# A change to a kernel

A Trainium2 kernel in raw Bass for eight cores. Each change is traced through the code before it is run; then its result is given, and at the end why.

## The inputs

From the reference program:

~~~python
D_MODEL = 1024
BATCH = 16
SEQ = 2048
DEPTH = 2
HEAD_DIM = 64
ROPE_THETA = 10000.0
BLOCK = 128
NORM_EPS = 1e-6
NEG_INF = -1e30
DA_HEADS = D_MODEL // (2 * HEAD_DIM)
DA_QK = DA_HEADS * 2 * HEAD_DIM
DA_V = DA_HEADS * 2 * HEAD_DIM
WINDOW = 128
SW_HEADS = D_MODEL // HEAD_DIM
SW_KV_HEADS = 4
SW_GROUP = SW_HEADS // SW_KV_HEADS
FFN_HIDDEN = ((8 * D_MODEL // 3 + 255) // 256) * 256
N_A = DEPTH // 2
N_B = DEPTH - N_A
def setup_inputs(seed: int = 0) -> dict:
    key = jax.random.key(seed)
    ks = jax.random.split(key, 24)
    f32 = jnp.float32
    def w(k, shape, fan_in):
        return jax.random.normal(k, shape, f32) * (fan_in ** -0.5)
    def gain(k, shape):
        return 1.0 + 0.02 * jax.random.normal(k, shape, f32)
    x = jax.random.normal(ks[0], (BATCH, SEQ, D_MODEL), f32)
    offset = jax.random.randint(ks[1], (BATCH, 1), 0, 4096, dtype=jnp.int32)
    positions = jnp.arange(SEQ, dtype=jnp.int32)[None, :] + offset
    return {
        'x': x,
        'positions': positions,
        'attn_norm': gain(ks[2], (DEPTH, D_MODEL)),
        'ffn_norm': gain(ks[3], (DEPTH, D_MODEL)),
        'w_gate_up': w(ks[4], (DEPTH, D_MODEL, 2 * FFN_HIDDEN), D_MODEL),
        'w_down': w(ks[5], (DEPTH, FFN_HIDDEN, D_MODEL), FFN_HIDDEN),
        'da_w_qkv': w(ks[6], (N_A, D_MODEL, 2 * DA_QK + DA_V), D_MODEL),
        'da_q_norm': gain(ks[7], (N_A, 2, HEAD_DIM)),
        'da_k_norm': gain(ks[8], (N_A, 2, HEAD_DIM)),
        'da_lambda': 0.1 * jax.random.normal(ks[9], (N_A, 4, HEAD_DIM), f32),
        'da_subln': gain(ks[10], (N_A, 2 * HEAD_DIM)),
        'da_w_o': w(ks[11], (N_A, DA_V, D_MODEL), DA_V),
        'kv_norm': gain(ks[12], (D_MODEL,)),
        'w_kv': w(ks[13], (D_MODEL, 2 * SW_KV_HEADS * HEAD_DIM), D_MODEL),
        'k_norm': gain(ks[14], (HEAD_DIM,)),
        'sw_w_q': w(ks[15], (N_B, D_MODEL, SW_HEADS * HEAD_DIM), D_MODEL),
        'sw_q_norm': gain(ks[16], (N_B, HEAD_DIM)),
        'sw_sinks': 0.5 * jax.random.normal(ks[17], (N_B, SW_HEADS), f32),
        'sw_w_o': w(ks[18], (N_B, SW_HEADS * HEAD_DIM, D_MODEL), SW_HEADS * HEAD_DIM),
    }
~~~

## The kernel

This version passes the check below. Parts that the changes do not touch are left out, as marked.

~~~python
import math
from contextlib import ExitStack
import numpy as np
import concourse.bass as bass
import concourse.mybir as mybir
from concourse.bass_utils import run_bass_kernel_spmd
F32 = mybir.dt.float32
BF16 = mybir.dt.bfloat16
I32 = mybir.dt.int32
ALU = mybir.AluOpType
AF = mybir.ActivationFunctionType
AX = mybir.AxisListType
D = 1024
S_LEN = 2048
NSEQ = 2
T = 512
NST = 4
NMT = S_LEN // T
NT = NSEQ * NMT
HID = 2816
NHC = 22
NDN = 11
EPS = 1e-6
NRING = 5
NX = 12
NSTG = 4
LAMBDA_INIT = 0.8 - 0.6 * math.exp(-0.3 * 0)
P_AN0, P_AN1, P_FN0, P_FN1, P_KVN = 0, 8, 16, 24, 32
P_QN0, P_KN0, P_SUB, P_KN1, P_QN1 = 40, 41, 42, 43, 44
P_SINK = 45
P_LAM = 61
P_INVF = 61 + 256
NPC = P_INVF + 1
C_ID, C_MCUR, C_MPREV, C_BONES, C_OMEAN, C_RPERM = 0, 128, 256, 384, 512, 640
NCC = 768
SLABS = ["qk%d" % n for n in range(8)] + ["v0_%d_%d" % (hf, q) for hf in range(2) for q in range(2)]
SLABS += ["wo0_%d" % n for n in range(4)] + ["gu0_%d" % i for i in range(NHC)] + ["dn0_%d" % k for k in range(NDN)]
SLABS += ["k1"] + ["q1_%d" % n for n in range(4)] + ["v1"] + ["wo1_%d" % n for n in range(4)]
SLABS += ["gu1_%d" % i for i in range(NHC)] + ["dn1_%d" % k for k in range(NDN)]
NSLAB = len(SLABS)
SLAB_ID = {s: i for i, s in enumerate(SLABS)}
def layers(s):
    return s < NT, s >= 1
def job_order(s):
    l0, l1 = layers(s)
    a = [(0, j) for j in range(16 if s == 0 else 8)] if l0 else []
    b = [(1, j) for j in range(10)] if l1 else []
    if l0 and l1:
        out = a[:4] + b[:5] + a[4:5] + b[5:8] + a[5:6] + b[8:] + a[6:]
    else:
        out = a + b
    return out, [(2, j) for j in range(8, 16)] if s + 1 < NT else []
NZ = [len(job_order(s)[0]) for s in range(NT + 1)]
JOBS = [job_order(s)[0] + job_order(s)[1] for s in range(NT + 1)]
JB = [sum(len(j) for j in JOBS[:s]) for s in range(NT + 2)]
def job_tile(s, k):
    return s + (0, -1, 1)[JOBS[s][k][0]]
def raw_banks():
    bank, before, held = [], [], {}
    for s in range(NT + 1):
        for k in range(len(JOBS[s])):
            n = JB[s] + k
            b = (0, 1, 2, 4)[n % 4] if k < NZ[s] else n % 2
            bank.append(b)
            before.append(held.get(b))
            held[b] = n
    return bank, before
RAW, RAW_BEFORE = raw_banks()
def n_values(s):
    l0, l1 = layers(s)
    return (4 if l1 else 0) + (8 if l0 else 0)
VB = [sum(n_values(q) for q in range(s)) for s in range(NT + 2)]
def swa_units(mt):
    units = []
    for st in range(NST):
        blks = [(st * 128, st, C_MPREV)] if 4 * mt + st > 0 else []
        blks.append((128 + st * 128, st + 1, C_MCUR))
        for g in range(2):
            for bi, blk in enumerate(blks):
                units.append((st, g, bi == 0, bi == len(blks) - 1) + blk)
    return units
def att_steps(u):
    return [(h, j) for h in range(8) for j in range(4 * (u % NMT) + 4)]
def prob_bases():
    bw, ba, n = [], [], 0
    for s in range(NT + 1):
        l0, l1 = layers(s)
        bw.append(n)
        n += len(swa_units((s - 1) % NMT)) if l1 else 0
        ba.append(n)
        n += len(att_steps(s)) if l0 else 0
    return bw, ba
PBW, PBA = prob_bases()
def norm_order():
    order = [(0, 0)]
    for s in range(NT + 1):
        l0, l1 = layers(s)
        order += [(3, s - 1)] if l1 else []
        if l0:
            order += [(1, s)] + ([(0, s + 1)] if s + 1 < NT else []) + [(2, s)]
    return {k: i for i, k in enumerate(order)}
def mask_counts():
    out, n = [], 0
    for s in range(NT + 1):
        l0, l1 = layers(s)
        for _ in swa_units((s - 1) % NMT) if l1 else []:
            n += 1
            out.append((n, True))
        for h, j in att_steps(s) if l0 else []:
            diag = j >= 4 * (s % NMT)
            n += int(diag)
            out.append((n, diag))
    return out
MASKED = mask_counts()
NORD = norm_order()
COST = {"raw": 0.87, "bon": 0.22, "rot": 0.22, "sS": 0.22, "sAV": 0.48, "S": 0.22, "AV": 0.48, "t1": 0.35, "t0": 0.35, "ss": 0.22,
        "wo1": 0.87, "g1": 0.87, "u1": 0.87, "wo0": 1.73, "dn1": 2.4, "dn0": 2.4, "nm": 0.7, "g0": 1.73, "u0": 1.73}
def cost(it):
    if it[0] == "gap":
        return it[1]
    if it[0] == "vv":
        return 0.87
    return COST.get(it[0], 0.0)
def weave(a, b):
    ta, tb = sum(map(cost, a)) or 1.0, sum(map(cost, b)) or 1.0
    out, i, j, ca, cb = [], 0, 0, 0.0, 0.0
    while i < len(a) or j < len(b):
        if j == len(b) or (i < len(a) and ca / ta <= cb / tb):
            ca += cost(a[i])
            out.append(a[i])
            i += 1
        else:
            cb += cost(b[j])
            out.append(b[j])
            j += 1
    return [it for it in out if it[0] != "gap"]
def norm_items(k, done_with_sums):
    return done_with_sums + [("rst", k)] + [("nm", k, c) for c in range(8)]
def z_items(s):
    l0, l1 = layers(s)
    n = NZ[s]
    vals = ([("vv", 0, st, 0) for st in range(NST)] if l1 else []) + ([("vv", 1, v, hf) for v in range(8) for hf in range(2)] if l0 else [])
    out = []
    chunks = [("nm", 2, c) for c in range(8)]
    if l1 and not l0:
        out += [("ss", 2, 7), ("rst", 2)] + chunks
    for k in range(n + 3):
        if k < n:
            out += [("raw", k, 0), ("raw", k, 1)]
        if 0 <= k - 1 < n:
            out.append(("bon", k - 1))
        if l0 and l1:
            if k == 0:
                out += [("ss", 2, 7), ("rst", 2)]
            if 1 <= k < 4:
                out += chunks[3 * k - 3:3 * k]
        if k >= n and vals:
            out.append(vals.pop(0))
        if 0 <= k - 3 < n:
            out.append(("rot", k - 3))
        if k >= n and vals:
            out.append(vals.pop(0))
    units = []
    if l1:
        nu = len(swa_units((s - 1) % NMT))
        for k in range(nu + 2):
            if k < nu:
                units.append(("sS", k, 0))
            if 0 <= k - 1 < nu:
                units.append(("smk", k - 1))
            if k >= 2:
                units.append(("sAV", k - 2))
            if k < nu:
                units.append(("sS", k, 1))
    return out + weave(units, vals) + ([("halo",)] if l1 else [])
def x_items(s):
    l0, l1 = layers(s)
    att, dense, up = [], [], []
    if l0:
        steps = att_steps(s)
        for k in range(len(steps) + 2):
            if k < len(steps):
                att.append(("S", k, 0))
            if 0 <= k - 1 < len(steps) and steps[k - 1][1] >= 4 * (s % NMT):
                att.append(("mk", k - 1))
            if k >= 2:
                h, j = steps[k - 2]
                if j == 0 and h > 0:
                    att.append(("gap", 0.8))
                att.append(("AV", k - 2))
                if j == 1 and h % 2 == 0 and h > 0:
                    att.append(("tail", h // 2 - 1))
            if k < len(steps):
                att.append(("S", k, 1))
    if l1:
        dense += [("gap", 1.0)] + [("t1", st) for st in range(NST)]
        for o in range(8):
            dense.append(("wo1", o, 0))
            if o > 0:
                dense.append(("ss", 3, o - 1))
            dense += [("wo1", o, 1), ("sq", 3, o)]
        dense += norm_items(3, [("gap", 1.0), ("ss", 3, 7), ("gap", 2.0)])
        for i in range(NHC):
            up += [("g1", i, 0), ("g1", i, 1), ("u1", i, 0), ("u1", i, 1)]
    n = att.index(("S", 18, 0)) if l0 and l1 and s % NMT < NMT - 1 else 0
    return weave(att[:n], dense if n else []) + weave(att[n:], up if n else dense + up)
def y_items(s):
    l0, l1 = layers(s)
    nxt = s + 1 < NT
    a, b = [], []
    if l1:
        for o in range(8):
            b += [("dn1", o, 0), ("dn1", o, 1), ("xo", o)]
            if o < 4 and l0:
                b.append(("xr", 4 + o))
    if l0:
        if not l1:
            a += [("xr", 4 + o) for o in range(4)]
        a += [("gap", 6.0), ("tail", 3), ("gap", 5.0)] + [("t0", st) for st in range(NST)] + [("gap", 1.0)]
        for o in range(8):
            a.append(("wo0", o))
            if o > 0:
                a.append(("ss", 1, o - 1))
            a.append(("sq", 1, o))
        a += [("gap", 1.0)] + norm_items(1, [("ss", 1, 7)]) + [("gap", 1.0)]
        if nxt:
            a[a.index(("t0", 3)) + 1:a.index(("t0", 3)) + 1] = [("pos",)] + [("xs", c) for c in range(4)]
    out = weave(a, b)
    if not l0:
        return out
    early = []
    for i in range(NHC):
        early.append(("g0", i))
        if nxt:
            if i == 0:
                early += [("xl", c) for c in range(4)]
            if i < 6:
                early += [("tab", 3 * i + q) for q in range(3)]
            if 3 <= i < 7:
                early += [("sq", 0, 2 * (i - 3)), ("sq", 0, 2 * (i - 3) + 1)]
        early.append(("u0", i))
        if nxt:
            if 3 <= i < 7:
                early += [("ss", 0, 2 * (i - 3)), ("ss", 0, 2 * (i - 3) + 1)]
            if i == 6:
                early.append(("rst", 0))
            if 7 <= i < 11:
                early += [("nm", 0, 2 * (i - 7)), ("nm", 0, 2 * (i - 7) + 1)]
        if i == 10:
            out += early
            early = []
    late = early
    for o in range(8):
        late.append(("dn0", o, 0))
        if o > 0:
            late.append(("ss", 2, o - 1))
        late += [("dn0", o, 1), ("sq", 2, o)]
    keys = []
    for k in range(NZ[s], len(JOBS[s])):
        keys += [("raw", k, 0), ("raw", k, 1), ("gap", 2.0), ("bon", k), ("gap", 6.0), ("rot", k), ("gap", 1.5)]
    return out + weave(keys, late)
PROLOGUE = [("xl", c) for c in range(4)] + [("xs", c) for c in range(4)] + [("pos",)] + [("tab", k) for k in range(18)]
for _c in range(8):
    PROLOGUE += [("sq", 0, _c), ("ss", 0, _c)]
PROLOGUE += [("cast", 0), ("cast", 1), ("rst", 0)] + [("nm", 0, c) for c in range(8)] + [("cast", n) for n in range(2, NRING)]
ITEMS = [z_items(s) + x_items(s) + y_items(s) for s in range(NT + 1)]
def item_slabs(s, it):
    kind = it[0]
    if kind == "raw":
        l, j = JOBS[s][it[1]]
        if l == 1:
            return [(s, "k1" if j < 2 else "q1_%d" % ((j - 2) // 2))]
        return [(s + l // 2, "qk%d" % (j // 2))]
    if kind == "vv":
        return [(s, "v1" if it[1] == 0 else "v0_%d_%d" % (it[2] // 4, it[3]))]
    if kind in ("wo0", "wo1"):
        return [(s, "%s_%d" % (kind, it[1] // 2))]
    if kind in ("g0", "u0", "g1", "u1"):
        return [(s, "gu%s_%d" % (kind[1], it[1]))]
    if kind in ("dn0", "dn1"):
        b = it[1] * NHC + it[2] * 11
        return [(s, "%s_%d" % (kind, k)) for k in range(b // 16, (b + 10) // 16 + 1)]
    return []
def load_order():
    order = []
    for s in range(NT + 1):
        for it in ITEMS[s]:
            order += [k for k in item_slabs(s, it) if k not in order[-400:]]
    return order
LOADS = load_order()
LOAD_ID = {k: n for n, k in enumerate(LOADS)}
CASTS = [name for s, name in LOADS if s == (0 if name in SLABS[:SLAB_ID["k1"]] else 1)]
CAST_ID = {name: m for m, name in enumerate(CASTS)}
FIRST_L1 = SLAB_ID["k1"]
def is_cast(n):
    s, name = LOADS[n]
    return s == (0 if SLAB_ID[name] < FIRST_L1 else 1)
# ... lines 298 to 300 left out
        for i, it in enumerate(ITEMS[s]):
# ... lines 302 to 311 left out
CAST_AT = cast_places()
SLAB_GAIN = {"k1": P_KVN, "v1": P_KVN}
SLAB_GAIN.update(("q1_%d" % n, P_AN1) for n in range(4))
def build_program():
# ... lines 316 to 318 left out
    dr["x"] = nc.dram_tensor("x", [NT, 128, 8, T], F32, kind="ExternalInput").ap()
    dr["pos"] = nc.dram_tensor("pos", [NSEQ, S_LEN], I32, kind="ExternalInput").ap()
    dr["w"] = nc.dram_tensor("w", [NSLAB, 128, 2048], F32, kind="ExternalInput").ap()
    dr["params"] = nc.dram_tensor("params", [128, NPC], F32, kind="ExternalInput").ap()
    dr["consts"] = nc.dram_tensor("consts", [128, NCC], F32, kind="ExternalInput").ap()
    out_d = nc.dram_tensor("out", [NT, 128, 8, T], F32, kind="ExternalOutput").ap()
    wscr = nc.dram_tensor("wscr", [NSLAB, 128, 2048], BF16).ap()
    def sb(name, shape, dt):
        return es.enter_context(nc.sbuf_tensor(name, shape, dt))
    def sem(name):
        return es.enter_context(nc.semaphore(name))
# ... lines 330 to 340 left out
    PT = [sb("PT%d" % i, [128, 1024], BF16) for i in range(3)]
# ... lines 342 to 348 left out
    t1 = [sb("t1_%d" % i, [128, T], F32) for i in range(2)]
# ... lines 350 to 353 left out
    sqn = [sb("sqn%d" % i, [128, T], BF16) for i in range(2)]
    rn = sb("rn", [128, T], F32)
# ... lines 356 to 360 left out
    prm = sb("prm", [128, NPC], F32)
    epsb = sb("epsb", [128, 1], F32)
# ... lines 363 to 366 left out
    ps = es.enter_context(nc.psum_tensor("ps", [128, 8 * 512], F32))
# ... lines 368 to 379 left out
    p_ss, p_raw, p_bon, p_rot, p_v, p_sc, p_av = sem("p_ss"), sem("p_raw"), sem("p_bon"), sem("p_rot"), sem("p_v"), sem("p_sc"), sem("p_av")
# ... lines 381 to 386 left out
    a_sin, a_sq, a_ln, a_rst, a_qsq, a_qln, a_qrs = sem("a_sin"), sem("a_sq"), sem("a_ln"), sem("a_rst"), sem("a_qsq"), sem("a_qln"), sem("a_qrs")
    a_v, a_p, a_oln, a_ors, a_par, a_cw = sem("a_v"), sem("a_p"), sem("a_oln"), sem("a_ors"), sem("a_par"), sem("a_cw")
# ... lines 389 to 391 left out
    d_h = [sem("d_h%d" % k) for k in range(4)]
# ... lines 393 to 398 left out
    def bank(b, c0=0, n=512):
        return ps[:, b * 512 + c0: b * 512 + c0 + n]
    def cc(off, n=128):
        return cbf[:, off:off + n]
    def slab_view(n, stride):
        return ring[n % NRING][:].rearrange("p (kc n) -> p kc n", n=stride)
    def xc(t, c):
        return xb[:, (8 * t + c) % NX, :]
    def x_loads(t, c):
        return sum(1 for q in range(t + 1) for k in range(8) if (8 * q + k) % NX == (8 * t + c) % NX)
    def x_ready(t, c):
        return x_in[(8 * t + c) % NX], 16 * x_loads(t, c)
    def x_free(t, c):
        n = x_loads(t, c) - 1
        return (x_out[(8 * t + c) % NX], 16 * n) if n else None
# ... lines 414 to 446 left out
    def rot_bank(s, k):
        return 5 + (JB[s] + k) % 2 if k < NZ[s] else 2
    def rope_done(n):
        return (d_rope, (n + 1) // 2), (g_rope, n // 2)
    def rot_free(n):
        return (d_rope, (n + 1) // 2) if n % 2 else (d_t2, n)
    def rope_row(s, k):
        l, j = JOBS[s][k]
        if l == 1:
            return K1T[:, j, 128:640] if j < 2 else q1T[:, j - 2, :]
        tok0 = (job_tile(s, k) % NMT) * T
        return hC[:, j, :] if j < 8 else KT0[:, j - 8, tok0:tok0 + T]
    def halo_count(t):
        return 2 * (t - t // NMT)
    def pe_program(pe):
        arrived = set()
        def weights(s, name):
            n = LOAD_ID[(s, name)]
            if n not in arrived:
                arrived.add(n)
                if is_cast(n):
                    pe.wait_ge(a_cw, CAST_ID[name] + 1)
                    pe.wait_ge(d_cw, CAST_ID[name] + 1)
                else:
                    pe.wait_ge(ring_in[n % NRING], in_value[n])
            return n
        def project(s, name, colo, act, b, kcs=range(8), h_in=None):
            sv = slab_view(weights(s, name), 256)
            for kc in kcs:
                if h_in:
                    pe.wait_ge(h_in[0], h_in[1] + kc + 1)
                mm = pe.matmul(bank(b), lhsT=sv[:, kc, colo:colo + 128], rhs=act[:, kc, :], start=(kc == 0), stop=(kc == 7))
            return mm
        def stats(t, k, c):
            n = 8 * NORD[(k, t)] + c
            pe.wait_ge(a_sq, n + 1)
            b = {0: 2, 1: 4, 2: 7, 3: 7}[k]
            pe.matmul(bank(b), lhsT=cc(C_OMEAN), rhs=sqn[n % 2][:], start=(c == 0), stop=(c == 7)).then_inc(p_ss, 1)
        def raw(s, k, half):
            n = JB[s] + k
            l, j = JOBS[s][k]
            b = RAW[n]
            if half == 0:
                if RAW_BEFORE[n] is not None:
                    pe.wait_ge(d_qn, RAW_BEFORE[n] + 1)
                if k < 4 and s > 0:
                    if b == 4:
                        pe.wait_ge(d_res[0], 16 * s - 1)
                    elif b == 2:
                        pe.wait_ge(*rot_free(JB[s]))
                if k == NZ[s] and s > 0:
                    pe.wait_ge(d_res[1], 16 * s)
                if l != 1 and (k == 0 or k == NZ[s]):
                    pe.wait_ge(d_h[0], 8 * (job_tile(s, k) + 1))
            kcs = range(4 * half, 4 * half + 4)
            if l != 1:
                mm = project(s + l // 2, "qk%d" % (j // 2), (j % 2) * 128, hA, b, kcs)
            elif j < 2:
                mm = project(s, "k1", j * 128, hB, b, kcs, h_in=(d_h[2], 8 * (s - 1)) if j == 0 else None)
            else:
                mm = project(s, "q1_%d" % ((j - 2) // 2), (j % 2) * 128, hB, b, kcs)
            if half:
                mm.then_inc(p_raw, 1)
        def bones(s, k):
            n = JB[s] + k
            pe.wait_ge(a_qsq, n + 1)
            if n >= 1:
                pe.wait_ge(a_qln, n)
            pe.matmul(bank(3), lhsT=cc(C_BONES), rhs=sqj[n % 2][:], start=True, stop=True).then_inc(p_bon, 1)
        def rotate(s, k):
            n = JB[s] + k
            pe.wait_ge(d_qn, n + 1)
            b = rot_bank(s, k)
            if k >= NZ[s]:
                if n >= 1:
                    pe.wait_ge(*rot_free(n))
            elif n >= 2:
                pe.wait_ge(*rot_free(n - 1))
                if k < 2 and b == 5 and s > 0:
                    pe.wait_ge(d_res[0], 16 * s)
            pe.matmul(bank(b), lhsT=cc(C_RPERM), rhs=qnb[n % 3][:], start=True, stop=True).then_inc(p_rot, 1)
        def values(s, l0, i, half):
            v = i + (4 if l0 and s >= 1 else 0)
            b = (7, 0, 1)[v % 3]
            if half == 0:
                if v >= 3:
                    pe.wait_ge(a_v, VB[s] + v - 2)
                elif v > 0:
                    last = max(n for n in range(JB[s], JB[s] + NZ[s]) if RAW[n] == b)
# ... lines 536 to 566 left out
        def window_values(s, ui):
# ... lines 568 to 571 left out
            if ui == 0:
                pe.wait_ge(a_v, VB[s] + 4)
                pe.wait_ge(d_qn, JB[s] + NZ[s])
            for half in range(2):
                for i in range(4):
# ... lines 577 to 584 left out
        def scores(u, k, half):
            mt = u % NMT
            h, j = att_steps(u)[k]
            step = PBA[u] + k
            st0 = max(0, j - 4 * mt)
            N = (NST - st0) * 128
            if k == 0 and half == 0:
                for w in rope_done(JB[u] + NZ[u]):
                    pe.wait_ge(*w)
            if step > 0:
                pe.wait_ge(a_p, 2 * step - 1 + half)
            p0 = 64 * half
            pe.matmul(bank(5 + half, 0, N), lhsT=KT0[p0:p0 + 64, h, j * 128:(j + 1) * 128], rhs=hC[p0:p0 + 64, h, st0 * 128:T],
                      start=True, stop=True, tile_position=(p0, 0)).then_inc(p_sc, 1)
        def attend(u, k):
            mt = u % NMT
            h, j = att_steps(u)[k]
            step = PBA[u] + k
            st0 = max(0, j - 4 * mt)
            pt = PT[step % 3]
            if MASKED[step][1]:
                pe.wait_ge(d_mask, MASKED[step][0])
            elif k + 2 >= len(att_steps(u)):
                pe.wait_ge(a_p, 2 * step + 2)
            if k == 0:
                pe.wait_ge(a_v, VB[u + 1])
                if u == 2:
                    pe.wait_ge(g_init, 5)
                if u > 0:
                    pe.wait_ge(d_ob1, 12 * u)
            for b in range(3):
                if j == 0 and h > 0:
                    pe.wait_ge(d_av, 3 * (8 * u + h - 1) + b + 1)
                groups = [(st, b) for st in range(st0, 3)] if b < 2 else [(3, 0), (3, 1)]
                for st, c in groups:
                    p0 = c * 512 + (st - st0) * 128
                    q = st if b < 2 else c
                    mm = pe.matmul(bank(2 + b, q * 129, 129), lhsT=pt[:, p0:p0 + 128], rhs=V0[:, j, h, 0:129],
                                   start=(j == 0 and q == 0), stop=(j == 4 * mt + st), skip_group_check=True)
            mm.then_inc(p_av, 1)
        def transposes(t, l, st):
            if l == 0:
                pe.wait_ge(d_ob, 8 * t + 8)
                b = 5 + st % 2
            else:
                pe.wait_ge(d_ob1, 12 * t + 3 * st + 3)
                b = st % 2
                if st < 2:
                    pe.wait_ge(a_v, VB[t + 2])
            if st >= 2:
                pe.wait_ge(a_tr[l], 4 * t + st - 1)
# ... lines 636 to 639 left out
        def out_proj(s, l, o, kcs):
            t = s - l
            if o == 0 and kcs[0] == 0:
                pe.wait_ge(a_tr[l], 4 * t + 4)
            if o >= 2 and kcs[0] == 0:
                pe.wait_ge(d_res[l], 16 * t + o - 1)
            mm = project(s, "wo%d_%d" % (l, o // 2), (o % 2) * 128, hB, (2 if l == 0 else 0) + o % 2, kcs)
            if kcs[-1] == 7:
                mm.then_inc(p_wo[l], 1)
        def gate_up0(u, i, up):
            n = NHC * u + i
            if i >= 2:
                if up:
                    pe.wait_ge(d_hid[0], n - 1)
                else:
                    pe.wait_ge(a_sg[0], n - 1)
            elif up and i == 1 and u > 0:
                pe.wait_ge(d_res[1], 16 * u)
            mm = project(u, "gu0_%d" % i, 128 * up, hC, 4 + 2 * (i % 2) + up, h_in=(d_h[1], 8 * u) if i == 0 and not up else None)
            mm.then_inc(p_u[0] if up else p_g[0], 1)
        def gate_up1(s, i, up, half):
            t = s - 1
            q = 2 * i + up
            if half == 0 and q >= 3:
                if (q - 3) % 2:
                    pe.wait_ge(d_hid[1], NHC * t + (q - 3) // 2 + 1)
                else:
                    pe.wait_ge(d_sg1, NHC * t + (q - 3) // 2 + 1)
            mm = project(s, "gu1_%d" % i, 128 * up, hA, (0, 1, 7)[q % 3], range(4 * half, 4 * half + 4),
                         h_in=(d_h[3], 8 * t) if q == 0 else None)
            if half:
                mm.then_inc(p_u[1] if up else p_g[1], 1)
        def down(s, l, o, half):
            t = s - l
# ... lines 674 to 727 left out
        for it in PROLOGUE:
            if it[0] == "ss":
                stats(0, 0, it[2])
        for s in range(NT + 1):
            zs = len(z_items(s))
            for n, it in enumerate(ITEMS[s]):
                if it[0] == "ss":
                    k = it[1]
                    t = {0: s + 1, 1: s, 2: s - 1 if n < zs else s, 3: s - 1}[k]
# ... lines 737 to 739 left out
    def act_program(act):
        def square(t, k, c):
            n = 8 * NORD[(k, t)] + c
            if k == 0:
                if c < 4:
                    act.wait_ge(*x_ready(t, c))
                    src = xc(t, c)
                else:
                    act.wait_ge(st_in[c - 4], 16 * (t + 1))
                    src = stage[:, c - 4, :]
            else:
                l = 0 if k < 3 else 1
                act.wait_ge(d_res[l], 16 * t + (8 if k == 2 else 0) + c + 1)
                src = xc(t, c)
            if n >= 2:
                act.wait_ge(p_ss, n - 1)
            act.activation(out=sqn[n % 2][:], in_=src, func=AF.Square).then_inc(a_sq, 1)
        def recip_root(t, k):
            m = NORD[(k, t)]
            b = {0: 2, 1: 4, 2: 7, 3: 7}[k]
            act.wait_ge(p_ss, 8 * m + 8)
            if k == 0 and t > 0:
                act.wait_ge(d_h[1], 8 * t)
            act.activation(out=rn[:], in_=bank(b), func=AF.Ln, bias=epsb[:, 0:1], scale=1.0).then_inc(a_ln, 1)
            act.wait_ge(a_ln, m + 1)
            act.activation(out=rn[:], in_=rn[:], func=AF.Exp, scale=-0.5).then_inc(a_rst, 1)
        def job_square(n):
            act.wait_ge(p_raw, n + 1)
            act.activation(out=sqj[n % 2][:], in_=bank(RAW[n]), func=AF.Square).then_inc(a_qsq, 1)
        def job_root(n):
            r = rj[n % 2]
            act.wait_ge(p_bon, n + 1)
            if n >= 2:
                act.wait_ge(d_qn, n - 1)
            act.activation(out=r[:], in_=bank(3), func=AF.Ln, bias=epsb[:, 0:1], scale=1.0).then_inc(a_qln, 1)
            act.wait_ge(a_qln, n + 1)
            act.activation(out=r[:], in_=r[:], func=AF.Exp, scale=-0.5).then_inc(a_qrs, 1)
        def values(s, l0, i):
            v = i + (4 if l0 and s >= 1 else 0)
            b = (7, 0, 1)[v % 3]
            act.wait_ge(p_v, VB[s] + v + 1)
            if l0:
                j, hf = 4 * (s % NMT) + i % 4, i // 4
                act.activation(out=V0[:, j, 4 * hf:4 * hf + 4, 0:128], in_=bank(b).rearrange("p (h e) -> p h e", h=4), func=AF.Copy).then_inc(a_v, 1)
            else:
                if i == 0 and (s - 1) % NMT > 0:
                    act.wait_ge(g_halo, halo_count(s - 1))
                act.activation(out=V1[:, 1 + i, :, 0:64], in_=bank(b, 0, 256).rearrange("p (g d) -> p g d", g=4), func=AF.Copy).then_inc(a_v, 1)
        def probs(step, half, N):
            act.wait_ge(p_sc, 2 * step + half + 1)
            if step >= 3 and half == 0:
                act.wait_ge(p_av, step - 2)
            act.activation(out=PT[step % 3][:, 512 * half:512 * half + N], in_=bank(5 + half, 0, N), func=AF.Exp, scale=0.125).then_inc(a_p, 1)
        def tail(u, k):
            n = 4 * u + k
            r = ssq[n % 2]
            act.wait_ge(d_ssq, 2 * n + 2)
            act.activation(out=r[:], in_=r[:], func=AF.Ln, bias=eps128[:, 0:1], scale=1.0).then_inc(a_oln, 1)
            act.wait_ge(a_oln, n + 1)
            act.activation(out=r[:], in_=r[:], func=AF.Exp, scale=-0.5).then_inc(a_ors, 1)
        def transposed(t, l, st):
            act.wait_ge(p_tr[l], 4 * t + st + 1)
            dst = hB[:, :, st * 128:(st + 1) * 128]
            src = bank((5 if l == 0 else 0) + st % 2).bitcast(BF16).rearrange("p (c t) -> p c t", c=8)
            if l == 0:
                act.activation(out=dst, in_=src, func=AF.Copy, scale=subg[:, 0:1]).then_inc(a_tr[0], 1)
            else:
                act.activation(out=dst, in_=src, func=AF.Copy).then_inc(a_tr[1], 1)
        def gate0(u, i):
            n = NHC * u + i
            act.wait_ge(p_g[0], n + 1)
            if i >= 2:
                act.wait_ge(d_hid[0], n - 1)
            act.activation(out=sgb[:, i % 2, :], in_=bank(4 + 2 * (i % 2)), func=AF.Silu).then_inc(a_sg[0], 1)
        def gate1(t, i):
            n = NHC * t + i
            act.wait_ge(p_g[1], n + 1)
            if i >= 2:
                act.wait_ge(d_hid[1], n - 1)
            act.activation(out=gate[i % 2][:], in_=bank((0, 1, 7)[(2 * i) % 3]), func=AF.Tanh, scale=0.5).then_inc(a_sg[1], 1)
        def table(t, k):
            if k == 9 or k == 17:
                act.wait_ge(d_tab, 18 * t + k + 1)
                dst = sinT if k == 9 else cosT
                act.activation(out=dst[t % 2][:], in_=t2[0][:], func=AF.Sin, scale=float(2 * np.pi)).then_inc(a_sin, 1)
        def cast(n):
            m, name = CAST_ID[LOADS[n][1]], LOADS[n][1]
# ... lines 827 to 837 left out
            else:
                act.activation(out=ring[n % NRING][:, 0:1024].rearrange("p (a n) -> p a n", a=2), in_=wst[m % NSTG][:, 0:2, :],
                               func=AF.Copy).then_inc(a_cw, 1)
        act.wait_ge(d_par, 2)
        act.activation(out=lam2[:], in_=lam2[:], func=AF.Exp).then_inc(a_par, 1)
        act.activation(out=esink[:], in_=prm[:, P_SINK:P_SINK + 16], func=AF.Exp).then_inc(a_par, 1)
        act.wait_ge(g_init, 4)
        act.wait_ge(d_par, 5)
        for it in PROLOGUE:
# ... lines 847 to 889 left out
    def dve_program(dve):
        def table(t, k):
# ... lines 892 to 898 left out
            if k == 1:
                dve.tensor_scalar(out=ta[:], in0=ta[:], scalar1=prm[:, P_INVF:P_INVF + 1], scalar2=float(1.0 / (2 * np.pi)),
                                  op0=ALU.mult, op1=ALU.mult).then_inc(d_tab, 1)
                return
            q, i = divmod(k - 2, 8)
            dst = (sinT if q == 0 else cosT)[t % 2]
            if i == 0:
                if q == 1:
# ... lines 907 to 910 left out
            elif i == 2:
                dve.tensor_copy(out=dst[:], in_=ti).then_inc(d_tab, 1)
            elif i == 3 or i == 5:
                dve.tensor_tensor(out=tb[:], in0=tb[:], in1=dst[:], op=ALU.subtract).then_inc(d_tab, 1)
            elif i == 4:
                dve.tensor_single_scalar(out=dst[:], in_=tb[:], scalar=0.5, op=ALU.is_gt).then_inc(d_tab, 1)
            elif i == 6:
                dve.tensor_single_scalar(out=dst[:], in_=tb[:], scalar=-0.5, op=ALU.is_lt).then_inc(d_tab, 1)
            else:
                dve.tensor_tensor(out=tb[:], in0=tb[:], in1=dst[:], op=ALU.add).then_inc(d_tab, 1)
        def norm(t, k, c):
            if c == 0:
                dve.wait_ge(a_rst, NORD[(k, t)] + 1)
            dst = {0: hA, 1: hC, 2: hB, 3: hA}[k]
            src = stage[:, c - 4, :] if k == 0 and c >= 4 else xc(t, c)
            if k == 2:
                dve.tensor_tensor(out=dst[:, c, :], in0=src, in1=rn[:], op=ALU.mult).then_inc(d_h[k], 1)
                return
            gcol = {0: P_AN0, 1: P_FN0, 3: P_FN1}[k]
            dve.scalar_tensor_tensor(out=dst[:, c, :], in0=src, scalar=prm[:, gcol + c:gcol + c + 1], in1=rn[:],
                                     op0=ALU.mult, op1=ALU.mult).then_inc(d_h[k], 1)
        def job_norm(s, k):
            n = JB[s] + k
            l, j = JOBS[s][k]
            gcol = (P_QN0 if j < 8 else P_KN0) if l != 1 else (P_KN1 if j < 2 else P_QN1)
            dve.wait_ge(a_qrs, n + 1)
            if n >= 3:
                dve.wait_ge(p_rot, n - 2)
                dve.wait_ge(g_t1, n - 2)
            dve.scalar_tensor_tensor(out=qnb[n % 3][:], in0=bank(RAW[n]), scalar=prm[:, gcol:gcol + 1], in1=rj[n % 2][:],
                                     op0=ALU.mult, op1=ALU.mult).then_inc(d_qn, 1)
        def job_rope(s, k):
            n = JB[s] + k
            l, j = JOBS[s][k]
            dve.wait_ge(p_rot, n + 1)
            rb = bank(rot_bank(s, k))
            if n % 2 and n >= 2:
                dve.wait_ge(g_rope, n // 2)
            dve.tensor_tensor(out=t2[1][:] if n % 2 else rb, in0=rb, in1=sinT[job_tile(s, k) % 2][:], op=ALU.mult).then_inc(d_t2, 1)
            if n % 2 == 0:
                if l == 1 and j < 2 and (s - 1) % NMT > 0:
                    dve.wait_ge(g_halo, halo_count(s - 1))
                dve.wait_ge(g_t1, n + 1)
                dve.wait_ge(d_t2, n + 1)
                dve.tensor_tensor(out=rope_row(s, k), in0=t1[0][:], in1=rb, op=ALU.add).then_inc(d_rope, 1)
        def window_out(t, st, b):
            n = 12 * t + 3 * st + b
# ... lines 958 to 967 left out
            dve.tensor_tensor(out=dst, in0=ov[:, :, 0:64], in1=dn[:, 0:nh].unsqueeze(2).to_broadcast([128, nh, 64]),
                              op=ALU.mult).then_inc(d_ob1, 1)
        def window_values(s, ui):
            st, g, first, last = swa_units((s - 1) % NMT)[ui][:4]
            if last:
                dve.wait_ge(p_av, PBW[s] + ui + 1)
                if g == 0:
                    window_out(s - 1, st, 0)
                else:
                    window_out(s - 1, st, 1)
                    window_out(s - 1, st, 2)
        def mask(step, moff, nq):
            pt = PT[step % 3][:].rearrange("p (c q n) -> p c q n", c=2, n=128)[:, :, 0:nq, :]
            dve.wait_ge(a_p, 2 * step + 2)
            dve.tensor_tensor(out=pt, in0=pt, in1=cc(moff).unsqueeze(1).unsqueeze(1).to_broadcast([128, 2, nq, 128]),
                              op=ALU.mult).then_inc(d_mask, 1)
        psa = ps[:, 2 * 512:4 * 512].rearrange("p (c n) -> p c n", c=2)[:, :, 0:387].rearrange("p c (s e) -> p c s e", e=129)
        psb = bank(4, 0, 258).rearrange("p (c e) -> p c e", e=129)
        def head_out(u, k):
# ... lines 987 to 997 left out
            dve.tensor_tensor(out=o[:, 0:3, :], in0=psa[:, 0, :, 0:128], in1=r[:, 0, 0:3].unsqueeze(2).to_broadcast([128, 3, 128]),
                              op=ALU.mult).then_inc(d_av, 1)
            if n >= 1:
                dve.wait_ge(d_ssq, n)
            dve.tensor_tensor(out=et[:, 0:3, :], in0=psa[:, 1, :, 0:128], in1=r[:, 1, 0:3].unsqueeze(2).to_broadcast([128, 3, 128]),
                              op=ALU.mult).then_inc(d_av, 1)
            dve.tensor_scalar(out=o[:, 3, :], in0=psb[:, 0, 0:128], scalar1=r[:, 0, 3:4], scalar2=None, op0=ALU.mult).then_inc(d_eo, 1)
            dve.tensor_scalar(out=et[:, 3, :], in0=psb[:, 1, 0:128], scalar1=r[:, 1, 3:4], scalar2=None, op0=ALU.mult).then_inc(d_av, 1)
            dve.wait_ge(d_av, 3 * n + 3)
            dve.wait_ge(d_eo, 2 * n + 1)
            dve.scalar_tensor_tensor(out=o, in0=et, scalar=neglam[:, 0:1], in1=o, op0=ALU.mult, op1=ALU.add).then_inc(d_eo, 1)
            dve.wait_ge(d_eo, 2 * n + 2)
            dve.tensor_tensor(out=et, in0=o, in1=o, op=ALU.mult).then_inc(d_sq, 1)
            dve.wait_ge(d_sq, n + 1)
            if n >= 4:
                dve.wait_ge(d_ob, n - 3)
            dve.tensor_reduce(out=ssq[(n // 2) % 2][:, n % 2, :], in_=et, axis=AX.X, op=ALU.add).then_inc(d_ssq, 1)
        def tail(u, k):
            m = 4 * u + k
            dve.wait_ge(a_ors, m + 1)
            if k == 0 and u > 0:
                dve.wait_ge(p_tr[1], 4 * u)
            for i in range(2):
                n = 2 * m + i
                h = 2 * k + i
                dve.tensor_tensor(out=ob[:, :, h * 128:(h + 1) * 128], in0=eo[n % 3],
                                  in1=ssq[m % 2][:, i, :].unsqueeze(2).to_broadcast([128, 4, 128]), op=ALU.mult).then_inc(d_ob, 1)
        def residual(t, l, part, o):
            if l == 0 and part == 0:
                dve.wait_ge(*x_ready(t, o))
            dve.wait_ge((p_dn if part else p_wo)[l], 8 * t + o + 1)
            b = ((2, 0), (4, 7))[part][l] + (o % 2 if l == 0 or part == 0 else -7 * (o % 2))
            dve.tensor_tensor(out=xc(t, o), in0=xc(t, o), in1=bank(b), op=ALU.add).then_inc(d_res[l], 1)
        def gate1(t, i):
            n = NHC * t + i
            dve.wait_ge(a_sg[1], n + 1)
            dve.scalar_tensor_tensor(out=gate[i % 2][:], in0=gate[i % 2][:], scalar=1.0, in1=bank((0, 1, 7)[(2 * i) % 3]),
                                     op0=ALU.add, op1=ALU.mult).then_inc(d_sg1, 1)
        def up1(t, i):
            n = NHC * t + i
            dve.wait_ge(p_u[1], n + 1)
            dve.wait_ge(d_sg1, n + 1)
            dve.scalar_tensor_tensor(out=hid[:, i, :], in0=gate[i % 2][:], scalar=0.5, in1=bank((0, 1, 7)[(2 * i + 1) % 3]),
                                     op0=ALU.mult, op1=ALU.mult).then_inc(d_hid[1], 1)
        def up0(u, i):
            n = NHC * u + i
            dve.wait_ge(p_u[0], n + 1)
            dve.wait_ge(a_sg[0], n + 1)
            dve.tensor_tensor(out=hid[:, i, :], in0=sgb[:, i % 2, :], in1=bank(5 + 2 * (i % 2)), op=ALU.mult).then_inc(d_hid[0], 1)
        def cast(n):
            m, name = CAST_ID[LOADS[n][1]], LOADS[n][1]
# ... lines 1049 to 1054 left out
            if name in SLAB_GAIN:
                g = SLAB_GAIN[name] + 4
                dve.tensor_tensor(out=dst.rearrange("p (a k n) -> p a k n", a=2, k=2), in0=src.rearrange("p a (k n) -> p a k n", k=2),
                                  in1=prm[:, g:g + 4].rearrange("p (a k) -> p a k", a=2).unsqueeze(3).to_broadcast([128, 2, 2, 256]),
                                  op=ALU.mult).then_inc(d_cw, 1)
            else:
                dve.tensor_copy(out=dst.rearrange("p (a n) -> p a n", a=2), in_=src).then_inc(d_cw, 1)
        lamv = prm[:, P_LAM:P_LAM + 256].rearrange("p (a b d) -> p a b d", a=2, b=2)
        dve.wait_ge(prm_in, 16)
        dve.tensor_tensor(out=lamw, in0=lamv[:, :, 0, :], in1=lamv[:, :, 1, :], op=ALU.mult).then_inc(d_par, 1)
        dve.wait_ge(d_par, 1)
        dve.tensor_reduce(out=lam2[:], in_=lamw, axis=AX.X, op=ALU.add).then_inc(d_par, 1)
# ... lines 1067 to 1070 left out
        dve.tensor_scalar(out=subg[:], in0=prm[:, P_SUB:P_SUB + 1], scalar1=(1.0 - LAMBDA_INIT) * math.sqrt(128.0), scalar2=None,
                          op0=ALU.mult).then_inc(d_par, 1)
        dve.wait_ge(d_par, 4)
        dve.wait_ge(a_par, 2)
        for it in PROLOGUE:
# ... lines 1076 to 1120 left out
    def pool_program(pool):
        def job_cos(s, k):
            n = JB[s] + k
            l, j = JOBS[s][k]
            pool.wait_ge(d_qn, n + 1)
            if n >= 2:
                pool.wait_ge(*((g_rope, n // 2) if n % 2 else (d_rope, n // 2)))
            pool.tensor_tensor(out=t1[n % 2][:], in0=qnb[n % 3][:], in1=cosT[job_tile(s, k) % 2][:], op=ALU.mult).then_inc(g_t1, 1)
        def job_sum(s, k):
            n = JB[s] + k
            if n % 2:
                pool.wait_ge(d_t2, n + 1)
                pool.wait_ge(g_t1, n + 1)
                pool.tensor_tensor(out=rope_row(s, k), in0=t1[1][:], in1=t2[1][:], op=ALU.add).then_inc(g_rope, 1)
        def halo(t):
            if t % NMT < NMT - 1:
                pool.wait_ge(p_av, PBW[t + 1] + len(swa_units(t % NMT)))
                pool.tensor_copy(out=K1T[:, :, 0:128], in_=K1T[:, :, 512:640]).then_inc(g_halo, 1)
                pool.tensor_copy(out=V1[:, 0, :, 0:64], in_=V1[:, 4, :, 0:64]).then_inc(g_halo, 1)
        def x_in_place(t, c):
            if x_free(t, c):
                pool.wait_ge(*x_free(t, c))
            pool.dma_start(out=xc(t, c), in_=dr["x"][t][:, c, :]).then_inc(x_in[(8 * t + c) % NX], 16)
        def x_staged(t, i):
            if t > 0:
                pool.wait_ge(p_tr[0], 4 * t)
            pool.dma_start(out=stage[:, i, :], in_=dr["x"][t][:, 4 + i, :]).then_inc(st_in[i], 16)
        def positions(t):
            if t > 0:
                pool.wait_ge(d_ob, 8 * t)
            q, m = divmod(t, NMT)
            ti = t1[1][:].bitcast(I32)
            pool.dma_start(out=ti, in_=dr["pos"][q:q + 1, m * T:(m + 1) * T].partition_broadcast(128)).then_inc(pos_in, 16)
        def store(t, o):
            pool.wait_ge(d_res[1], 16 * t + 8 + o + 1)
            pool.dma_start(out=out_d[t][:, o, :], in_=xc(t, o)).then_inc(x_out[(8 * t + o) % NX], 16)
        pool.dma_start(out=cbf[:], in_=dr["consts"]).then_inc(cbf_in, 16)
        pool.memset(epsb[:], EPS).then_inc(g_init, 1)
        pool.memset(eps128[:], 128.0 * EPS).then_inc(g_init, 1)
        pool.memset(V0[:, 0:8, :, 128:130], 1.0).then_inc(g_init, 1)
        pool.memset(V1[:, :, :, 64:66], 1.0).then_inc(g_init, 1)
        for it in PROLOGUE:
# ... lines 1163 to 1198 left out
    def sp_program(sp):
        sp.dma_start(out=prm[:], in_=dr["params"]).then_inc(prm_in, 16)
        def stage_weights(m):
            if m < NSLAB:
                if m >= NSTG:
                    sp.wait_ge(a_cw, m - NSTG + 1)
                    sp.wait_ge(d_cw, m - NSTG + 1)
                sp.dma_start(out=wst[m % NSTG], in_=dr["w"][SLAB_ID[CASTS[m]]].rearrange("p (a n) -> p a n", a=4)).then_inc(w_in[m % NSTG], 16)
# ... lines 1207 to 1236 left out
def host_pack(inputs):
    f = np.float32
    prm = np.zeros((128, NPC), f)
    def pc(v):
        return np.ascontiguousarray(np.asarray(v, f).reshape(8, 128).T)
# ... lines 1242 to 1249 left out
    prm[:, P_KN1] = np.tile(np.asarray(inputs["k_norm"], f), 2)
    prm[:, P_QN1] = np.tile(np.asarray(inputs["sw_q_norm"], f)[0], 2)
# ... lines 1252 to 1254 left out
    prm[:, P_INVF] = np.tile(inv, 4)
# ... lines 1256 to 1262 left out
    R = np.zeros((128, 128), f)
# ... lines 1264 to 1272 left out
    def cols(w):
        n = w.shape[1] // 256
        return w.reshape(8, 128, n, 256).transpose(2, 1, 0, 3).reshape(n, 128, 2048)
# ... lines 1276 to 1291 left out
def pack_x(x):
    return np.ascontiguousarray(x.reshape(NT, T, 8, 128).transpose(0, 3, 2, 1))
def unpack_out(o):
    return o.reshape(NT, 128, 8, T).transpose(0, 3, 2, 1).reshape(NSEQ, S_LEN, D)
_PROG = {}
# ... lines 1297 to 1302 left out
    prm, c = host_pack(inputs)
# ... lines 1304 to 1318 left out
~~~

## The check

Each version is built for the chip and then run in the instruction-level simulator with its race detector on. The run must end, and the outputs must be finite and agree with the reference within bounds. A version can fail by a data race, a semaphore race, a deadlock, NaN or inf, wrong values, a read of memory that it has not written, or a refusal by the build. The simulator fills memory that was never written with NaN and refuses most reads of bytes that still belong to an earlier tile. The race detector takes semaphore waits and drains, with what follows from them, as order. Queue order serves between TensorE's matmuls and transposes, except in the row-tile case below; on another engine it does not order a compute instruction's write after an earlier compute instruction's read, whatever the distance. It also counts as data races, when nothing orders them, two engines on one PSUM bank and 32-partition quadrant, reads included; two matmuls from different row tiles of one tiling mode into one bank and quadrant; and two Pool instructions in which different Q7 cores both read or both write the same 16 partitions, the cores being counted from each operand's start partition. A wait on an engine's compute instruction covers its earlier compute instructions. Most reads of SBUF or PSUM bytes last written under another tensor's name are refused, padding included.

## Change 1, to the kernel above

~~~diff
--- before.py
+++ after.py
@@ -46,7 +46,7 @@
     a = [(0, j) for j in range(16 if s == 0 else 8)] if l0 else []
     b = [(1, j) for j in range(10)] if l1 else []
     if l0 and l1:
-        out = a[:4] + b[:5] + a[4:5] + b[5:8] + a[5:6] + b[8:] + a[6:]
+        out = a[:5] + b[:5] + a[5:6] + b[5:8] + a[6:7] + b[8:] + a[7:]
     else:
         out = a + b
     return out, [(2, j) for j in range(8, 16)] if s + 1 < NT else []
@@ -60,12 +60,13 @@
     for s in range(NT + 1):
         for k in range(len(JOBS[s])):
             n = JB[s] + k
-            b = (0, 1, 2, 4)[n % 4] if k < NZ[s] else n % 2
+            b = (0, 1, 4, 2)[k % 4] if k < NZ[s] else n % 2
             bank.append(b)
             before.append(held.get(b))
             held[b] = n
     return bank, before
 RAW, RAW_BEFORE = raw_banks()
+STAT = (2, 1, 7, 7)
 def n_values(s):
     l0, l1 = layers(s)
     return (4 if l1 else 0) + (8 if l0 else 0)
@@ -136,6 +137,8 @@
     return [it for it in out if it[0] != "gap"]
 def norm_items(k, done_with_sums):
     return done_with_sums + [("rst", k)] + [("nm", k, c) for c in range(8)]
+def late_values(s):
+    return [("vv", 1, v, hf) for v in (6, 7) for hf in range(2)] if all(layers(s)) else []
 def z_items(s):
     l0, l1 = layers(s)
     n = NZ[s]
@@ -160,6 +163,8 @@
             out.append(("rot", k - 3))
         if k >= n and vals:
             out.append(vals.pop(0))
+    late = len(late_values(s))
+    out, vals = out + vals[:3], vals[3:len(vals) - late]
     units = []
     if l1:
         nu = len(swa_units((s - 1) % NMT))
@@ -192,18 +197,23 @@
                     att.append(("tail", h // 2 - 1))
             if k < len(steps):
                 att.append(("S", k, 1))
+            if k < 2:
+                att += late_values(s)[2 * k:2 * k + 2]
     if l1:
-        dense += [("gap", 1.0)] + [("t1", st) for st in range(NST)]
+        dense += [("gap", 1.0)] + [("t1", st) for st in range(NST)] + [("gap", 2.0)]
         for o in range(8):
             dense.append(("wo1", o, 0))
             if o > 0:
                 dense.append(("ss", 3, o - 1))
             dense += [("wo1", o, 1), ("sq", 3, o)]
-        dense += norm_items(3, [("gap", 1.0), ("ss", 3, 7), ("gap", 2.0)])
+        dense += norm_items(3, [("gap", 2.5), ("ss", 3, 7), ("gap", 2.0)])
         for i in range(NHC):
             up += [("g1", i, 0), ("g1", i, 1), ("u1", i, 0), ("u1", i, 1)]
     n = att.index(("S", 18, 0)) if l0 and l1 and s % NMT < NMT - 1 else 0
-    return weave(att[:n], dense if n else []) + weave(att[n:], up if n else dense + up)
+    m = 1 + max((att.index(it) for it in late_values(s)), default=-1)
+    if n:
+        return att[:m] + weave(att[m:n], dense) + weave(att[n:], up)
+    return att[:m] + weave(att[m:], dense + up)
 def y_items(s):
     l0, l1 = layers(s)
     nxt = s + 1 < NT
@@ -216,13 +226,13 @@
     if l0:
         if not l1:
             a += [("xr", 4 + o) for o in range(4)]
-        a += [("gap", 6.0), ("tail", 3), ("gap", 5.0)] + [("t0", st) for st in range(NST)] + [("gap", 1.0)]
+        a += [("gap", 6.0), ("tail", 3), ("gap", 5.0)] + [("t0", st) for st in range(NST)] + [("gap", 4.0)]
         for o in range(8):
             a.append(("wo0", o))
             if o > 0:
                 a.append(("ss", 1, o - 1))
             a.append(("sq", 1, o))
-        a += [("gap", 1.0)] + norm_items(1, [("ss", 1, 7)]) + [("gap", 1.0)]
+        a += [("gap", 1.0)] + norm_items(1, [("ss", 1, 7)]) + [("gap", 2.0)]
         if nxt:
             a[a.index(("t0", 3)) + 1:a.index(("t0", 3)) + 1] = [("pos",)] + [("xs", c) for c in range(4)]
     out = weave(a, b)
@@ -236,28 +246,29 @@
                 early += [("xl", c) for c in range(4)]
             if i < 6:
                 early += [("tab", 3 * i + q) for q in range(3)]
-            if 3 <= i < 7:
-                early += [("sq", 0, 2 * (i - 3)), ("sq", 0, 2 * (i - 3) + 1)]
+            if 2 <= i < 6:
+                early += [("sq", 0, 2 * (i - 2)), ("sq", 0, 2 * (i - 2) + 1)]
         early.append(("u0", i))
         if nxt:
-            if 3 <= i < 7:
-                early += [("ss", 0, 2 * (i - 3)), ("ss", 0, 2 * (i - 3) + 1)]
-            if i == 6:
+            if 2 <= i < 6:
+                early += [("ss", 0, 2 * (i - 2)), ("ss", 0, 2 * (i - 2) + 1)]
+            if i == 5:
                 early.append(("rst", 0))
-            if 7 <= i < 11:
-                early += [("nm", 0, 2 * (i - 7)), ("nm", 0, 2 * (i - 7) + 1)]
+            if 6 <= i < 10:
+                early += [("nm", 0, 2 * (i - 6)), ("nm", 0, 2 * (i - 6) + 1)]
         if i == 10:
             out += early
             early = []
     late = early
     for o in range(8):
-        late.append(("dn0", o, 0))
+        late += [("dn0", o, 0), ("dn0", o, 1)]
         if o > 0:
             late.append(("ss", 2, o - 1))
-        late += [("dn0", o, 1), ("sq", 2, o)]
+        late.append(("sq", 2, o))
     keys = []
-    for k in range(NZ[s], len(JOBS[s])):
-        keys += [("raw", k, 0), ("raw", k, 1), ("gap", 2.0), ("bon", k), ("gap", 6.0), ("rot", k), ("gap", 1.5)]
+    for k in range(NZ[s], len(JOBS[s]), 2):
+        keys += [("raw", k, 0), ("raw", k, 1), ("gap", 2.5), ("bon", k), ("raw", k + 1, 0), ("raw", k + 1, 1), ("gap", 2.5), ("bon", k + 1)]
+        keys += [("gap", 4.5), ("rot", k), ("gap", 4.5), ("rot", k + 1), ("gap", 4.5)]
     return out + weave(keys, late)
 PROLOGUE = [("xl", c) for c in range(4)] + [("xs", c) for c in range(4)] + [("pos",)] + [("tab", k) for k in range(18)]
 for _c in range(8):
@@ -480,8 +491,7 @@
         def stats(t, k, c):
             n = 8 * NORD[(k, t)] + c
             pe.wait_ge(a_sq, n + 1)
-            b = {0: 2, 1: 4, 2: 7, 3: 7}[k]
-            pe.matmul(bank(b), lhsT=cc(C_OMEAN), rhs=sqn[n % 2][:], start=(c == 0), stop=(c == 7)).then_inc(p_ss, 1)
+            pe.matmul(bank(STAT[k]), lhsT=cc(C_OMEAN), rhs=sqn[n % 2][:], start=(c == 0), stop=(c == 7)).then_inc(p_ss, 1)
         def raw(s, k, half):
             n = JB[s] + k
             l, j = JOBS[s][k]
@@ -607,7 +617,10 @@
             elif k + 2 >= len(att_steps(u)):
                 pe.wait_ge(a_p, 2 * step + 2)
             if k == 0:
+                pe.wait_ge(a_v, VB[u + 1] - len(late_values(u)) // 2)
+            if (h, j) == (4, 0):
                 pe.wait_ge(a_v, VB[u + 1])
+            if k == 0:
                 if u == 2:
                     pe.wait_ge(g_init, 5)
                 if u > 0:
@@ -756,13 +769,12 @@
             act.activation(out=sqn[n % 2][:], in_=src, func=AF.Square).then_inc(a_sq, 1)
         def recip_root(t, k):
             m = NORD[(k, t)]
-            b = {0: 2, 1: 4, 2: 7, 3: 7}[k]
             act.wait_ge(p_ss, 8 * m + 8)
-            if k == 0 and t > 0:
-                act.wait_ge(d_h[1], 8 * t)
-            act.activation(out=rn[:], in_=bank(b), func=AF.Ln, bias=epsb[:, 0:1], scale=1.0).then_inc(a_ln, 1)
+            if m > 0:
+                act.wait_ge(a_rst, m)
+            act.activation(out=rn[:], in_=bank(STAT[k]), func=AF.Ln, bias=epsb[:, 0:1], scale=1.0).then_inc(a_ln, 1)
             act.wait_ge(a_ln, m + 1)
-            act.activation(out=rn[:], in_=rn[:], func=AF.Exp, scale=-0.5).then_inc(a_rst, 1)
+            act.activation(out=bank(STAT[k]), in_=rn[:], func=AF.Exp, scale=-0.5).then_inc(a_rst, 1)
         def job_square(n):
             act.wait_ge(p_raw, n + 1)
             act.activation(out=sqj[n % 2][:], in_=bank(RAW[n]), func=AF.Square).then_inc(a_qsq, 1)
@@ -924,10 +936,10 @@
             dst = {0: hA, 1: hC, 2: hB, 3: hA}[k]
             src = stage[:, c - 4, :] if k == 0 and c >= 4 else xc(t, c)
             if k == 2:
-                dve.tensor_tensor(out=dst[:, c, :], in0=src, in1=rn[:], op=ALU.mult).then_inc(d_h[k], 1)
+                dve.tensor_tensor(out=dst[:, c, :], in0=src, in1=bank(STAT[k]), op=ALU.mult).then_inc(d_h[k], 1)
                 return
             gcol = {0: P_AN0, 1: P_FN0, 3: P_FN1}[k]
-            dve.scalar_tensor_tensor(out=dst[:, c, :], in0=src, scalar=prm[:, gcol + c:gcol + c + 1], in1=rn[:],
+            dve.scalar_tensor_tensor(out=dst[:, c, :], in0=src, scalar=prm[:, gcol + c:gcol + c + 1], in1=bank(STAT[k]),
                                      op0=ALU.mult, op1=ALU.mult).then_inc(d_h[k], 1)
         def job_norm(s, k):
             n = JB[s] + k
~~~

### Trace

**Step 1. The hunks.**
- `job_order`: five layer-0 jobs lead instead of four.
- `raw_banks`: z jobs take `(0, 1, 4, 2)[k % 4]`. `STAT = (2, 1, 7, 7)` moves norm 1 from bank 4 to bank 1.
- `late_values`, `z_items`, `x_items`: values 6 and 7 of layer 0 move into the attention head.
- `x_items` and `y_items`: gaps change, the `sq/ss/rst/nm 0` items come one i earlier, `dn0` halves become adjacent, key jobs go in pairs.
- `attend`: the `a_v` wait splits.
- `recip_root` and `norm`: Exp writes `bank(STAT[k])`, DVE reads it there, the `d_h[1]` wait goes and an `a_rst` wait comes.

**Step 2. Job order and ring.** `a` has 8 jobs and `b` has 10. The pieces 5+5+1+3+1+2+1 make 18, each job once. Slab loads run qk0, qk1, qk2, k1, q1_0, q1_1, q1_2, qk3, q1_3. qk2 is now held from k=4 to k=10 while three more slabs are used. qk3 takes the slot of qk2 five loads later and is first used at a[6], after a[5]. Five slots suffice.

**Step 3. Halo and parity.** JB is even (24 jobs, then 26 each). k1 j=0 moves from k=4 to k=5, so its sum is now on Pool, which has no `g_halo` wait. Could it overwrite K1T 512:640 while the halo copy reads it? `job_sum` has `pool.wait_ge(g_t1, n + 1)`, a completion of a Pool instruction issued after the halo, and that covers the copy. j=1 sits at k=6, even, so DVE still waits `g_halo` before a rope that PE later waits on.

**Step 4. Raw banks.** k=0 takes bank 0 and k=1 bank 1; `RAW_BEFORE` gives the late key job. k=2 takes bank 4: `d_res[0]` at 16s-1 is the o=6 residual of dn0, the last one in bank 4. k=3 takes bank 2: `rot_free(JB[s])` covers the last late rotation. At s=NT there are no late jobs, yet job 0 is k1, whose `h_in` waits all of `d_h[2]`, a DVE instruction after the earlier residuals and norms. At s=0, `d_h[0] >= 8` precedes k=3 into the prologue's bank 2.

**Step 5. Exp into PSUM: legality and rn.** The ScalarE output is fp32. Each norm instruction has one PSUM tensor input, `in1`, with `src` in SBUF; the Trainium skill's PSUM page allows one. rn is now touched by ACT alone in the printed lines. Ln overwriting rn after the previous Exp's read is ordered by `act.wait_ge(a_rst, m)`. The m order (3, 1, 0, 2 per stage, with 2 issued in the next z) equals issue order, so the wait cannot block itself. The removed `d_h[1]` wait guarded only rn against DVE reads that are gone.

**Step 6. Who next overwrites each STAT bank while DVE reads it?**
- Bank 2, norm 0: the next writer is the late rotation. The first late raw waits `d_h[0] >= 8*(tile+1)`, so all eight chunks are done. Stats 0 start after g0 i=0, which waited all `d_h[1]` and hence the wo0 residuals of bank 2.
- Bank 1, norm 1: wo0 uses 2 and 3, dn1 uses 7 and 0, t0 uses 5 and 6, gate_up0 uses 4 to 7. The next writer is a late raw with odd n, after the same `d_h[0]` wait, which covers norm 1 as earlier DVE work. At s=NT-1, the `d_h[2]` wait of step 4 covers it.
- Bank 1 before stats 1: gate_up1 readers are DVE `gate1` and `up1`, and ACT Tanh. `a_sq` follows `d_res[0]`, later on DVE, and is itself later on ACT. At s=0 the earlier readers are ACT values copies, covered too.
- Bank 7, norm 2: the next writer is value v=0, which has no bank wait printed. PE has issued raw k1 j=0 by then, both halves with `h_in`, reaching 8(s-1)+8. Every chunk is read.
- Bank 7, norm 3: gate_up1 q=2 has no wait, but q=0 waits all of `d_h[3]` in its two halves. Stats 3 follow ACT's copy of v=9 through `a_sq`.

**Step 7. has_written state.** Exp leaves the bits alone. Each following group in banks 1, 2 and 7 opens with a start flag, so no old value accumulates.

**Step 8. Late values.** vals has 20 entries for s from 1 to NT-1. Six go in the three k>=n trips, three follow, seven are woven, and four are late: v=10 in bank 0 and v=11 in bank 1. Their bank reuse waits are on `a_v` of v=7 and v=8. They serve i=6 and 7, hf=1, so heads 4 to 7 at j=4mt+2 and 4mt+3. `attend` k=0 waits VB[u+1]-2, which covers i=0 to 5; `(4, 0)` waits the rest. Heads 0 to 3 never read them. At s=0 and s=NT, `late` is 0 and the slices are whole.

Could they clash with t1 in banks 0 and 1? `a_v >= VB[t + 2]` orders st 0 and 1, and ACT meets the late values in `att[:m]`, ahead of all dense items. Does norm 3 overwrite hA while they read it? Norm 3 waits `a_rst`, ACT waits `p_ss`, and those matmuls follow the late values on PE. No other weights are used between, so nothing there needs the slots of v0_1_0 and v0_1_1; the slot release (`freed`), which has to keep them resident, is left out.

**Step 9. Key pairs.** For an even n, the order is raw n, bones n, raw n+1, bones n+1, rot n, rot n+1. `job_square(n+1)` reuses the sqj of n-1, read by bones before raw n+1. Norm n+1 needs `p_rot >= n-1` and `g_t1 >= n-1`, met by the previous pair. rot n+1 in bank 2 waits `d_rope (n+2)//2`, the even rope, and rot of the next even job waits `d_t2`. bones waits `a_qln`. No cycle forms; the Pool item mapping is left out, but at rot items it would have the same order as in z.

**Step 10. Moved items for deadlock.** sq n needs `p_ss >= n-1`; pairs at i=2 to 5 keep that. xl is issued at i=0, before sq at i=2. `tail` 0 waits `p_tr[1] 4u`; t1 sits near the front of dense, well before the tail at step 11 (or 35 when mt=3). wo0 o=4 falls near 0.6 of its list, while xr 4 comes after dn1 o=0 at 0.13, so the x load is reachable. In `late`, ss 2 of o-1 follows sq of o-1.

**Step 11. Hidden lines.** `window_scores` may name a job count for its rope wait. b's last job moved from index 15 to 16, with NZ still 18; its lines are not printed. `cast_places` derives from ITEMS.

**Step 12. Weighing.** No fault was met. The riskiest new access is DVE reading bank 7 in norm 2 before values v=0, closed by `h_in=(d_h[2], 8 * (s - 1))` on raw k1. The remaining risk is `window_scores`. The forecast is a pass.

Verdict before the run: it passes the check (chance of passing: 82 in 100).

### Result

The version passed the check. It also gave the right result on a Trainium2 chip.

## Why change 1 passed

A near version deadlocked:

~~~text
DeadlockException: Deadlock detected!
simulate(): machine quiescent with 5 timeline(s) still parked — deadlock:
  Core 0: ACT waits for PE, PE waits for ACT.
  Core 0: ACT is stuck at I-26739 (EventSemaphore, just before kernel.py:816): p_tr1 (Sem153) is 0 and must be >= 1. PE I-2286 (Matmult, kernel.py:648) would add 1, but comes 8 instructions after I-2278, where PE is stuck; 31 more instructions would add to it.
  Core 0: PE is stuck at I-2278 (EventSemaphore, just before kernel.py:648): a_v (Sem171) is 19 and must be >= 20. ACT I-26753 (Activation, kernel.py:792) would add 1, but comes 14 instructions after I-26739, where ACT is stuck; 76 more instructions would add to it.
[cut]
~~~

From that version to this one:

~~~diff
--- before.py
+++ after.py
@@ -201,5 +201,5 @@
                 att += late_values(s)[2 * k:2 * k + 2]
     if l1:
-        dense += [("gap", 3.0)] + [("t1", st) for st in range(NST)] + [("gap", 2.0)]
+        dense += [("gap", 1.0)] + [("t1", st) for st in range(NST)] + [("gap", 2.0)]
         for o in range(8):
             dense.append(("wo1", o, 0))
@@ -211,5 +211,8 @@
             up += [("g1", i, 0), ("g1", i, 1), ("u1", i, 0), ("u1", i, 1)]
     n = att.index(("S", 18, 0)) if l0 and l1 and s % NMT < NMT - 1 else 0
-    return weave(att[:n], dense if n else []) + weave(att[n:], up if n else dense + up)
+    m = 1 + max((att.index(it) for it in late_values(s)), default=-1)
+    if n:
+        return att[:m] + weave(att[m:n], dense) + weave(att[n:], up)
+    return att[:m] + weave(att[m:], dense + up)
 def y_items(s):
     l0, l1 = layers(s)
~~~

The break could come most easily where the last two layer-0 values move into the attention items. `transposes` for `l == 1` and `st < 2` waits `a_v` at `VB[t + 2]`, which counts every value of the stage. ACT and PE each run in item order, so both late values must stand before `("t1", 0)`. `att[:m] + weave(att[m:n], dense)` guarantees that, as does `att[:m] + weave(att[m:], dense + up)`. `m` ends after the last late value.

The near version wove `att[:n]` with `dense` by cost share and relied on `("gap", 3.0)`. At s=1, `VB[1]` is 8 and `VB[2]` is 20. Recounted, the shares are about 19.9 for attention and 32.2 for dense. After both halves of value 6 attention stands at 2.18/19.9, about 0.110. That exceeds 3.0/32.2, about 0.093, so `t1` 0 lands before value 7.

The message agrees: `a_v` is 19 (8+4+7) and must be 20. PE is parked at I-2278, while the missing copy I-26753 stands 14 instructions behind ACT's I-26739. That ACT instruction waits for `p_tr1` from PE's I-2286. The printed message thus shows the cycle. The passing version lowers the gap to 1.0 and still holds, so the prefix, not the gap, decides.

The trace in hindsight. Step 8 decided it: it asked about banks 0 and 1, and its closure, "ACT meets the late values in `att[:m]`, ahead of all dense items", is the order whose lack deadlocked the near version. It took that mainly as a bank question and did not follow the circular wait; Step 10, on deadlock, placed `t1` only against the tail. No step's conclusion proved false here; only Step 3's count "then 26 each" is loose, since s=7 has no late jobs and so 18, and JB stays even all the same. Recounted and agreeing: 20 values as 6+3+7+4, 18 jobs, wo0 o=4 at about 0.59, dn1 o=0 at about 0.13. Step 11 left `window_scores` and the derived `cast_places` open, and Steps 8 and 9 rested partly on the left-out `freed` and Pool item mapping; the pass settles these for the checker, and the reported chip run gave the right result.

To carry over. When work items move into a cost-weighted weave of streams shared by two in-order engines, check that every increment counted by another stream's wait is placed ahead of that wait, by list structure or by recounting the shares, since a gap of estimated cost only shifts shares.
